# A change to a kernel

A Trainium2 kernel in raw Bass. Each change is traced through the code before it is run; then its result is given, and at the end why.

## The inputs

From the reference program:

~~~python
D_MODEL = 2048
BATCH = 1
SEQ = 256
DEPTH = 2
DEC_BATCH = 1
DEC_SEQ = 32
PAST_LEN = 256
CHUNK = 64
N_MIXERS = 2
N_LRU_LAYERS = (DEPTH + 1) // 2
N_POOL_LAYERS = DEPTH // 2
D_RNN = D_MODEL
LRU_HEADS = 8
LRU_BLOCK = D_RNN // LRU_HEADS
CONV_WIDTH = 4
LRU_C = 8.0
POOL_WINDOWS = (2, 4, 8, 16)
POOL_GROUPS = 4
POOL_GROUP_DIM = D_MODEL // POOL_GROUPS
POOL_STATE = max(POOL_WINDOWS) - 1
MOE_GROUPS = 4
MOE_EXPERTS_PER_GROUP = 4
N_EXPERTS = MOE_GROUPS * MOE_EXPERTS_PER_GROUP
MOE_TOP_K = 2
D_EXPERT = 512
DEEPNORM_ALPHA = (2.0 * DEPTH) ** 0.25
DEEPNORM_BETA = (8.0 * DEPTH) ** -0.25
LN_EPS = 1e-5
kernel_name = "hawk_pool_hmoe_stream_step"
F32 = jnp.float32
~~~

The reference program's inputs, by name, type and shape:

~~~text
x_prompt: float32 [1, 256, 2048]
x_sample: float32 [1, 32, 2048]
state_lru_h: float32 [1, 1, 2048]
state_lru_conv: float32 [1, 1, 3, 2048]
state_pool: float32 [1, 1, 15, 2048]
lru_w_in: float32 [1, 2048, 4096]
lru_conv_w: float32 [1, 4, 2048]
lru_conv_b: float32 [1, 2048]
lru_w_a: float32 [1, 8, 256, 256]
lru_b_a: float32 [1, 8, 256]
lru_w_x: float32 [1, 8, 256, 256]
lru_b_x: float32 [1, 8, 256]
lru_lambda: float32 [1, 2048]
lru_w_out: float32 [1, 2048, 2048]
pool_w: float32 [1, 4, 512, 512]
pool_scale: float32 [1, 2048]
ln_g: float32 [2, 2, 2048]
ln_b: float32 [2, 2, 2048]
moe_router_g_w: float32 [2, 2048, 4]
moe_router_g_b: float32 [2, 4]
moe_router_e_w: float32 [2, 2048, 16]
moe_router_e_b: float32 [2, 16]
moe_w_gate_up: float32 [2, 16, 2048, 1024]
moe_w_down: float32 [2, 16, 512, 2048]
~~~

## The kernel

This version passes the check below. Parts that the changes do not touch are left out, as marked.

~~~python
import numpy as np
import concourse.bass as bass
from concourse import mybir
from contextlib import ExitStack
F32 = mybir.dt.float32
F32R = mybir.dt.float32r
I32 = mybir.dt.int32
ALU = mybir.AluOpType
ACT = mybir.ActivationFunctionType
AX = mybir.AxisListType
D = 2048
KD = D // 128
TP, TS = 256, 32
T = TP + TS
TILES = [(0, 128), (128, 128), (256, 32)]
HEADS = 8
CW = 4
TG = TP + TS + CW - 1
SEAM = TP + CW - 2
UX = TG + CW - 1
NG, NE = 4, 4
FE = 512
KF = FE // 128
W = 96
MORE = T // (W + 1)
PW = 15
PT = TS + PW
ALPHA = 4.0 ** 0.25
EPS = 1e-5
NSLOT, SLOT = 6, 4096
SLOT0 = 4
C_OUT = 3 * HEADS
N_OUT = 8
C_MOE0 = C_OUT + N_OUT
PER_WIN = 24
DN_WIN = 8
C_POOL = C_MOE0 + NG * PER_WIN
C_MOE1 = C_POOL + NG
DONE_MOE0 = C_MOE0
DONE_POOL = DONE_MOE0 + NG * DN_WIN
DONE_MOE1 = DONE_POOL + NG
NPART, PART = 4, 512
PARTS_CHUNK = SLOT // PART
PARTS_GU = 4 * PARTS_CHUNK
PARTS_WIN = NE * PARTS_GU
WINDOW_ORDER = [("gu", 0), ("gu", 1), ("dn", 0), ("gu", 2), ("dn", 1), ("gu", 3), ("dn", 2), ("dn", 3)]
KINDS = [kind for kind, e in WINDOW_ORDER for _ in range(4 if kind == "gu" else 2)]
WINDOW_POS = {we: sum(4 if k == "gu" else 2 for k, _ in WINDOW_ORDER[:i]) for i, we in enumerate(WINDOW_ORDER)}
V_CW, V_CB, V_BA, V_BX, V_LAM, V_LNG, V_LNB, V_SCALE, V_H0, V_CONV0 = 0, 4, 5, 6, 7, 8, 12, 16, 17, 18
def slot_of(n):
    return (n + SLOT0) % NSLOT
def dmas_of(n):
    return 2 if n < C_OUT and n % 3 == 2 else 1
def ready_at(n):
    return 16 * sum(dmas_of(m) for m in range(n % NSLOT, n + 1, NSLOT))
LRU_LINKS = 28
MOE_LINKS = 5
CREDIT = 16
class SelfOrder:
    def __init__(self, eng, sem):
        self.eng, self.sem, self.n, self.i, self.per = eng, sem, 0, None, 0
    def start(self, i, per):
        self.i, self.per, self.n = i, per, 0
    def __call__(self, ins):
        self.n += 1
        ins.then_inc(self.sem, 1)
        self.eng.wait_ge(self.sem, self.n if self.i is None else self.i * self.per + self.n)
    def check(self):
        assert self.n == self.per, (self.n, self.per)
def encoder_step(nc, A, O):
    ctx = ExitStack()
    with ctx:
        def sb(name, shape, dt=F32):
            return ctx.enter_context(nc.sbuf_tensor(name, shape, dt))
        def sem(name):
            return ctx.enter_context(nc.semaphore(name))
        ring = sb("ring", [128, NSLOT, SLOT])
        xT = sb("xT", [128, KD, T])
        z = xT
        xtok = sb("xtok", [128, 3, D])
        arena = sb("arena", [128, 4096])
        prmT = sb("prmT", [128, 24 * KD])
        wrT = sb("wrT", [128, 2, 20, KD])
        brow = sb("brow", [1, 2, 20])
# ... lines 85 to 87 left out
        before = sb("before", [128, 128])
# ... lines 89 to 99 left out
        tiny = sb("tiny", [128, 1])
        mark = sb("mark", [1, 32])
        uext = sb("uext", [128, 2, UX])
        sq = sb("sq", [128, 2, T])
        mean = sb("mean", [128, T])
        rstd = sb("rstd", [128, T])
        nmr = sb("nmr", [128, T])
# ... lines 107 to 124 left out
        ps = ctx.enter_context(nc.psum_tensor("ps", [128, 8, 512], F32))
        def carve(tensor, at, *shape):
            n = int(np.prod(shape))
            v = tensor[:, at:at + n]
            names = " ".join("abc"[:len(shape)])
            kw = {"abc"[i]: s for i, s in enumerate(shape[1:], 1)}
            return v.rearrange(f"p ({names}) -> p {names}", **kw) if len(shape) > 1 else v
        whi = sb("whi", [128, NPART, PART], F32R)
        wlo = sb("wlo", [128, NPART, PART], F32R)
        xhi = sb("xhi", [128, KD, W], F32R)
        xlo = sb("xlo", [128, KD, W], F32R)
        osb = carve(arena, 0, D)
        act = [carve(arena, 2048 + 384 * i, KF, W) for i in range(2)]
        th = carve(arena, 2816, FE)
        P = carve(arena, 3328, 3, W)
        S = carve(arena, 3616, T)
        gslot = carve(arena, 3904, NE)
        prow = carve(sq[:, :, :].rearrange("p a t -> p (a t)"), 0, 3, 128)
        xTf = xT[:, :, :].rearrange("p k t -> p (k t)")
        wbase = [arena, xTf]
        wrow = [(b[0:16, 0:512].rearrange("k (p g) -> k p g", g=4),
                 b[0:16, 512:2560].rearrange("k (p g) -> k p g", g=16)) for b in wbase]
        pstrow = arena[0:120, 2560:2816].rearrange("r (a p) -> r a p", a=2)
        prow_out = arena[0:PT, 0:D]
        UC, GG, GS, TR, TX, AA, TL = [carve(arena, i * 2 * TG, 2, TG) for i in range(7)]
        xtf = xtok[:, :, :].rearrange("p i d -> p (i d)")
        yT = carve(xtf, 0, KD, T)
        PX = PW + TP + PW + TS
# ... lines 153 to 157 left out
        ring_ready = [sem(f"ring_ready{i}") for i in range(NSLOT)]
        chunks_done = sem("chunks_done")
        hi_ready, lo_ready, parts_used = sem("hi_ready"), sem("lo_ready"), sem("parts_used")
# ... lines 161 to 184 left out
        two = range(2)
# ... lines 186 to 192 left out
        aux_full = [sem(f"aux_full{i}") for i in two]
        aux_act = [sem(f"aux_act{i}") for i in two]
        aux_dve = [sem(f"aux_dve{i}") for i in two]
        th_ready = [sem(f"th_ready{i}") for i in two]
        gated = [sem(f"gated{i}") for i in two]
        xhi_ready = [sem(f"xhi_ready{i}") for i in two]
        o_act = [sem(f"o_act{i}") for i in two]
        o_dve = [sem(f"o_dve{i}") for i in two]
        vmoe = [sem(f"vmoe{i}") for i in two]
# ... lines 202 to 212 left out
        def ring_at(n):
            return ring[:, slot_of(n), :]
        block = ctx.enter_context(nc.Block())
        @block.sync
        def _(eng):
# ... lines 218 to 221 left out
            def lru_head(h, hh, it):
                for j in range(3):
# ... lines 224 to 233 left out
                    else:
# ... lines 235 to 237 left out
                        for a, w in enumerate((w_a, w_x)):
                            src = w[bass.ds(h * (256 * 256), 256 * 256)]\
                                .rearrange("(k p j) -> p k j", k=2, p=128)
                            eng.dma_start(dst[:, a * 512:(a + 1) * 512].rearrange("p (k j) -> p k j", k=2), src)\
                               .then_inc(ring_ready[slot_of(n)], 16)
            for hh in range(2):
                lru_head(hh, hh, None)
# ... lines 245 to 248 left out
            for i in range(N_OUT):
                n = C_OUT + i
                eng.wait_ge(chunks_done, n - NSLOT + 1)
                eng.dma_start(ring_at(n).rearrange("p (k c) -> p k c", c=256), w_out[:, :, i * 256:(i + 1) * 256])\
                   .then_inc(ring_ready[slot_of(n)], 16)
            def window_loads(l, group, seq, base, first=False):
                def snap(v):
                    return v if isinstance(v, int) else eng.snap(v)
                n = base
                done = DONE_MOE0 if l == 0 else DONE_MOE1
                for kind, e in WINDOW_ORDER:
                    for c in range(4 if kind == "gu" else 2):
                        w, per_expert, k = (gu_w[l], D * 2 * FE, 4) if kind == "gu" else (dn_w[l], FE * D, 2)
                        at = snap(group * (NE * per_expert) + (e * per_expert + c * 128 * SLOT))
                        p = n - base
                        last = (p - NSLOT) % PER_WIN
                        before_w = 0 if p >= NSLOT else 1
                        upto = KINDS[:last + 1]
                        dn_need = snap(seq * DN_WIN + (done + upto.count("dn") - before_w * DN_WIN))
                        lo_need = snap(seq * PARTS_WIN + (l * NG * PARTS_WIN + CREDIT + PARTS_CHUNK *
                                           (upto.count("gu") - before_w * KINDS.count("gu"))))
                        if first and before_w:
                            eng.wait_ge(chunks_done, snap(seq * DN_WIN + (done - NSLOT + 1 + p)))
                        elif KINDS[last] == "dn":
                            eng.wait_ge(chunks_done, dn_need)
                        else:
                            eng.wait_ge(lo_ready, lo_need)
                        src = w[bass.ds(at, 128 * SLOT)].rearrange("(k p f) -> p k f", k=k, p=128)
                        dst = ring_at(n).rearrange("p (k f) -> p k f", k=k)
                        eng.dma_start(dst, src).then_inc(ring_ready[slot_of(n)], 16)
                        n += 1
            extra = 0
            for l, base in enumerate((C_MOE0, C_MOE1)):
                if l == 1:
                    for g in range(NG):
                        n = C_POOL + g
                        if g < 2:
                            lo_need = eng.snap(extra * PARTS_WIN + (CREDIT + NG * PARTS_WIN - (1 - g) * PARTS_CHUNK))
                            eng.wait_ge(lo_ready, lo_need)
                        else:
                            need = eng.snap(extra * DN_WIN + (DONE_POOL - 4 + (g - 1)))
                            eng.wait_ge(chunks_done, need)
                        eng.dma_start(ring_at(n)[:, 0:2048].rearrange("p (k j) -> p k j", k=4), pool_w[g])\
                           .then_inc(ring_ready[slot_of(n)], 16)
                window_loads(l, 0, extra, base, first=True)
                with eng.Fori(1, NG) as w:
# ... lines 295 to 328 left out
        def _(eng):
# ... lines 330 to 337 left out
            def rows(v, src):
                r0, q = (v % 8) * KD, v // 8
                eng.dma_start(prow[r0:r0 + src.shape[0], q, :], src).then_inc(prm_in, 16)
# ... lines 341 to 414 left out
            def layer_norm(n, vec):
                for k in range(KD):
                    if n in (0, 2):
                        eng.wait_ge(z_ready[n], k + 1)
                    elif k == 0:
                        eng.wait_ge(zall[n], 1)
                    if k >= 2:
                        eng.wait_ge(sq_used[n], k - 1)
                    eng.activation(sq[:, k % 2, :], z[:, k, :], ACT.Square).then_inc(sq_ready[n], 1)
                eng.wait_ge(var_ready[n], 1)
                eng.activation(rstd[:, :], rstd[:, :], ACT.Sqrt).then_inc(std_ready[n], 1)
                for k in range(KD):
                    if k % 4 == 0:
                        eng.wait_ge(norm_q[n], k // 4 + 1)
                    g, b = (V_LNG + vec) * KD + k, (V_LNB + vec) * KD + k
                    eng.activation(xT[:, k, :], z[:, k, :], ACT.Identity, scale=prmT[:, g:g + 1],
                                   bias=prmT[:, b:b + 1]).then_inc(x_ready[n], 1)
            def moe(l):
# ... lines 433 to 438 left out
                if l == 0:
                    eng.wait_ge(cstT_full, 1)
                    eng.activation(cstT[:, :], ps[:, 2, 0:128], ACT.Copy).then_inc(cstT_ready, 1)
                    eng.wait_ge(cstT_ready, 1)
                    dst = [O["lru_conv_prompt"][0, 0, k] for k in range(3)] + [O["lru_conv_sample"][0, 0, k] for k in range(3)]
# ... lines 444 to 446 left out
                eng.wait_ge(route_ready[l], 1)
                n_win = eng.value_load(route_i[0:1, l, 0:1], min_val=NG, max_val=NG + MORE)
                base = C_MOE0 if l == 0 else C_MOE1
                done = DONE_MOE0 if l == 0 else DONE_MOE1
                with eng.Fori(0, n_win) as w:
                    seq = w if l == 0 else w + act_extra[0]
                    def high_parts(e, part):
                        n0 = base + WINDOW_POS["gu", e]
                        for q in part:
                            n, at = n0 + q // PARTS_CHUNK, q % PARTS_CHUNK
                            if at == 0:
                                eng.wait_ge(ring_ready[slot_of(n)], seq * 64 + ready_at(n))
                            eng.wait_ge(parts_used, seq * PARTS_WIN + ((l * NG + 0) * PARTS_WIN + e * PARTS_GU + q + 1))
                            eng.activation(whi[:, q % NPART, :], ring_at(n)[:, at * PART:(at + 1) * PART], ACT.Copy)\
                               .then_inc(hi_ready, 1)
                    def transposed(e):
                        eng.wait_ge(aux_full[l], w * 26 + (7 + e))
                        eng.activation(act[e % 2][:, :, :].rearrange("p f w -> p (f w)"), ps[:, 6 + e % 2, 0:KF * W],
                                       ACT.Copy).then_inc(aux_act[l], 1)
                    high_parts(0, range(NPART))
                    eng.wait_ge(aux_full[l], w * 26 + 1)
                    eng.activation(S[0:W, :], ps[0:W, 6, 0:T], ACT.Copy).then_inc(aux_act[l], 1)
                    eng.wait_ge(aux_full[l], w * 26 + 2)
                    eng.activation(gslot[0:W, :], ps[0:W, 7, 0:NE], ACT.Copy, scale=0.5).then_inc(aux_act[l], 1)
                    for q in range(4):
                        eng.wait_ge(aux_full[l], w * 26 + (3 + q))
                        eng.activation(xhi[:, 4 * q:4 * q + 4, :],
                                       ps[:, 6 + q % 2, 0:4 * W].rearrange("p (k w) -> p k w", k=4), ACT.Copy)\
                           .then_inc(xhi_ready[l], 1)
                    for e in range(NE):
                        high_parts(e, range(NPART if e == 0 else 0, PARTS_GU))
                        if e >= 1:
                            transposed(e - 1)
                        eng.wait_ge(parts_used, seq * PARTS_WIN + (l * NG * PARTS_WIN + NPART + (e + 1) * PARTS_GU))
                        eng.activation(th[0:W, :], ps[0:W, 0, :], ACT.Tanh, scale=0.5).then_inc(th_ready[l], 1)
                    transposed(3)
                    eng.wait_ge(chunks_done, seq * DN_WIN + (done + DN_WIN))
                    for b in range(2):
                        last = eng.activation(osb[0:W, b * 512:(b + 1) * 512], ps[0:W, 2 + b, :], ACT.Copy)
                    last.then_inc(o_act[l], 1)
                if l == 0:
                    act_extra.append(eng.snap(n_win - NG))
# ... lines 489 to 506 left out
        def _(eng):
# ... lines 508 to 585 left out
            def layer_norm(n):
                for k in range(KD):
                    eng.wait_ge(sq_ready[n], k + 1)
                    mm(ps[:, 6, 0:T], onesd[:, :], sq[:, k % 2, :], start=(k == 0), stop=(k == KD - 1))\
                        .then_inc(sq_used[n], 1)
                eng.wait_ge(zsum_ready[n], 1)
                mm(ps[:, 7, 0:T], onesd[:, :], zsum[:, :], start=True, stop=True).then_inc(stat_done[n], 1)
            def moe(l):
# ... lines 594 to 620 left out
                n_win = eng.value_load(route_i[0:1, l, 0:1], min_val=NG, max_val=NG + MORE)
                with eng.Fori(0, n_win) as w:
                    seq = w if l == 0 else w + pe_extra[0]
                    def gate_up(e, chunks):
                        if chunks[0] == 0:
                            eng.wait_ge(gated[l], w * 4 + (e + 1))
                        for c in chunks:
                            if e == 0:
                                eng.wait_ge(aux_dve[l], w * 20 + (3 + c))
                            for q in range(c * PARTS_CHUNK, (c + 1) * PARTS_CHUNK):
                                k, half, buf = q // 2, q % 2, q % NPART
                                eng.wait_ge(lo_ready, seq * PARTS_WIN + (l * NG * PARTS_WIN + CREDIT + e * PARTS_GU + q + 1))
                                o = ps[0:W, half, :]
                                mm(o, xhi[:, k, :], whi[:, buf, :], start=(k == 0), stop=False)
                                mm(o, xlo[:, k, :], whi[:, buf, :], start=False, stop=False)
                                mm(o, xhi[:, k, :], wlo[:, buf, :], start=False, stop=(k == KD - 1))\
                                    .then_inc(parts_used, 1)
                    def transpose_act(e):
                        eng.wait_ge(gated[l], w * 4 + (e + 2))
                        if e < 2:
                            eng.wait_ge(aux_dve[l], w * 20 + (5 + e))
                        else:
                            eng.wait_ge(aux_act[l], w * 6 + (1 + e))
                        for f in range(KF):
                            last = nc.tensor.transpose(ps[:, 6 + e % 2, f * W:(f + 1) * W],
                                                       th[0:W, f * 128:(f + 1) * 128], ident[0:W, 0:W])
                        last.then_inc(aux_full[l], 1)
                    def down(e, chunks):
                        if chunks[0] == 0:
                            eng.wait_ge(aux_act[l], w * 6 + (3 + e))
                            if e == 0:
                                eng.wait_ge(o_act[l], w + 1)
                                eng.wait_ge(o_dve[l], w + 1)
                        for c in chunks:
                            n = base + WINDOW_POS["dn", e] + c
                            eng.wait_ge(ring_ready[slot_of(n)], seq * 64 + ready_at(n))
                            wv = ring_at(n).rearrange("p (k f) -> p k f", k=2)
                            for kk in range(2):
                                for j in range(4):
                                    last = mm(ps[0:W, 2 + j, :], act[e % 2][:, 2 * c + kk, :],
                                              wv[:, kk, j * 512:(j + 1) * 512],
                                              start=(e == 0 and c == 0 and kk == 0),
                                              stop=(e == 3 and c == 1 and kk == 1))
                            last.then_inc(chunks_done, 1)
                    eng.wait_ge(P_ready[l], w + 1)
                    eng.wait_ge(aux_dve[l], w * 20 + 1)
                    for i, (t0, m) in enumerate(TILES):
                        last = nc.tensor.transpose(ps[0:W, 6, t0:t0 + m], P[0:m, i, :], ident[0:m, 0:m])
                    last.then_inc(aux_full[l], 1)
                    eng.wait_ge(aux_dve[l], w * 20 + 2)
                    for i in range(3):
                        last = mm(ps[0:W, 7, 0:NE], P[:, i, :], gate4[:, i, :], start=(i == 0), stop=(i == 2))
                    last.then_inc(aux_full[l], 1)
                    for q in range(4):
                        if q < 2:
                            eng.wait_ge(aux_act[l], w * 6 + (1 + q))
                        else:
                            eng.wait_ge(aux_dve[l], w * 20 + (1 + q))
                        for b in range(4):
                            k = 4 * q + b
                            for i in range(3):
                                last = mm(ps[:, 6 + q % 2, b * W:(b + 1) * W], xtok[:, i, k * 128:(k + 1) * 128],
                                          P[:, i, :], start=(i == 0), stop=(i == 2))
                        last.then_inc(aux_full[l], 1)
                    gate_up(0, range(4))
                    for e in range(3):
                        gate_up(e + 1, range(3))
                        transpose_act(e)
                        gate_up(e + 1, range(3, 4))
                        if e < 2:
                            down(e, range(2))
                    down(2, range(1))
                    transpose_act(3)
                    down(2, range(1, 2))
                    down(3, range(2))
                    eng.wait_ge(o_act[l], w + 2)
                    eng.wait_ge(o_dve[l], w + 2)
                    for j in range(KD):
                        if j < 2:
                            eng.wait_ge(aux_act[l], w * 6 + (5 + j))
                        else:
                            eng.wait_ge(aux_dve[l], w * 20 + (5 + j))
                        mm(ps[:, 6 + j % 2, 0:T], osb[0:W, j * 128:(j + 1) * 128], S[0:W, :], start=True, stop=True)\
                            .then_inc(aux_full[l], 1)
                if l == 0:
                    pe_extra.append(eng.snap(n_win - NG))
# ... lines 707 to 735 left out
        def _(eng):
            V = nc.vector
            link = SelfOrder(eng, vself)
            TS_, TT_, STT = V.tensor_scalar, V.tensor_tensor, V.scalar_tensor_tensor
# ... lines 740 to 754 left out
            def signal(s, n=1):
                marks.append(0)
                c = len(marks)
                V.memset(mark[0:1, c:c + 1], 0.0).then_inc(s, n)
# ... lines 759 to 803 left out
                    def prm(v, b):
                        return prmT[:, bass.ds(h * 2 + (b + v * KD), 1)]
# ... lines 806 to 850 left out
            def layer_norm(n):
                V.tensor_reduce(zsum[:, :], z[:, :, :].rearrange("p k t -> p t k"), AX.X, ALU.add)\
                    .then_inc(zsum_ready[n], 1)
                eng.wait_ge(stat_done[n], 1)
                link(V.tensor_copy(mean[:, :], ps[:, 7, 0:T]))
                link(TT_(nmr[:, :], mean[:, :], mean[:, :], ALU.mult))
                link(STT(nmr[:, :], ps[:, 6, 0:T], EPS, nmr[:, :], ALU.add, ALU.subtract))
                TS_(rstd[:, :], nmr[:, :], EPS * 0.5, None, ALU.max).then_inc(var_ready[n], 1)
                eng.wait_ge(std_ready[n], 1)
                link(V.reciprocal(rstd[:, :], rstd[:, :]))
                link(STT(nmr[:, :], mean[:, :], -1.0, rstd[:, :], ALU.mult, ALU.mult))
                for q in range(4):
                    zq = z[:, 4 * q:4 * q + 4, :]
                    link(TT_(zq, zq, rstd[:, :].unsqueeze(1).to_broadcast([128, 4, T]), ALU.mult))
                    TT_(zq, zq, nmr[:, :].unsqueeze(1).to_broadcast([128, 4, T]), ALU.add).then_inc(norm_q[n], 1)
            def bc(v, n):
                return v.to_broadcast([128, 3, n])
            def first_max(out, v, m, tmp, tmp1):
                link(V.tensor_reduce(m[:, :, 0], v[:, :, :], AX.X, ALU.max))
                link(TT_(tmp[:, :, :], v[:, :, :], bc(m[:, :, :], 4), ALU.is_equal))
                fw = firstw[:, :].unsqueeze(1).to_broadcast([128, 3, 4])
                link(TT_(tmp[:, :, :], tmp[:, :, :], fw, ALU.mult))
                link(V.tensor_reduce(tmp1[:, :, 0], tmp[:, :, :], AX.X, ALU.max))
                link(TT_(out[:, :, :], tmp[:, :, :], bc(tmp1[:, :, :], 4), ALU.is_equal))
            def moe(l):
# ... lines 876 to 945 left out
                def one_hot():
                    for i in range(3):
                        ins = TS_(P[:, i, :], iota_f[:, 0:W], slotno[:, i, :], None, ALU.is_equal)
                    return ins.then_inc(P_ready[l], 1)
                one_hot()
                eng.wait_ge(ax_ready[l], KD)
                eng.wait_ge(route_ready[l], 1)
                n_win = eng.value_load(route_i[0:1, l, 0:1], min_val=NG, max_val=NG + MORE)
                base = C_MOE0 if l == 0 else C_MOE1
                done = DONE_MOE0 if l == 0 else DONE_MOE1
                with eng.Fori(0, n_win) as w:
                    seq = w if l == 0 else w + dve_extra[0]
                    lk = SelfOrder(eng, vmoe[l])
                    lk.start(w, MOE_LINKS)
                    def low_parts(e, part):
                        n0 = base + WINDOW_POS["gu", e]
                        for q in part:
                            n, at = n0 + q // PARTS_CHUNK, q % PARTS_CHUNK
                            eng.wait_ge(hi_ready, seq * PARTS_WIN + (l * NG * PARTS_WIN + e * PARTS_GU + q + 1))
                            TT_(wlo[:, q % NPART, :], ring_at(n)[:, at * PART:(at + 1) * PART],
                                whi[:, q % NPART, :].bitcast(F32), ALU.subtract).then_inc(lo_ready, 1)
                    low_parts(0, range(NPART))
                    for q in range(4):
                        eng.wait_ge(xhi_ready[l], w * 4 + (q + 1))
                        TT_(xlo[:, 4 * q:4 * q + 4, :], ps[:, 6 + q % 2, 0:4 * W].rearrange("p (k w) -> p k w", k=4),
                            xhi[:, 4 * q:4 * q + 4, :].bitcast(F32), ALU.subtract).then_inc(aux_dve[l], 1)
                    for e in range(NE):
                        low_parts(e, range(NPART if e == 0 else 0, PARTS_GU))
                        eng.wait_ge(th_ready[l], w * 4 + (e + 1))
                        lk(STT(th[0:W, :], th[0:W, :], 1.0, ps[0:W, 0, :], ALU.add, ALU.mult))
                        if e == 0:
                            eng.wait_ge(aux_act[l], w * 6 + 2)
                        STT(th[0:W, :], th[0:W, :], gslot[0:W, e:e + 1], ps[0:W, 1, :], ALU.mult, ALU.mult)\
                            .then_inc(gated[l], 1)
                    lk(TS_(slotno[:, :, :], slotno[:, :, :], -float(W), None, ALU.add))
                    one_hot()
                    eng.wait_ge(P_ready[l], w + 2)
                    eng.wait_ge(chunks_done, seq * DN_WIN + (done + DN_WIN))
                    for b in range(2, 4):
                        ins = V.tensor_copy(osb[0:W, b * 512:(b + 1) * 512], ps[0:W, 2 + b, :])
                    ins.then_inc(o_dve[l], 1)
                    for j in range(KD):
                        eng.wait_ge(aux_full[l], w * 26 + (11 + j))
                        TT_(z[:, j, :], z[:, j, :], ps[:, 6 + j % 2, 0:T], ALU.add).then_inc(aux_dve[l], 1)
                    lk.check()
                signal(zall[1 + 2 * l], 1)
                eng.wait_ge(zall[1 + 2 * l], 1)
                if l == 0:
                    dve_extra.append(eng.snap(n_win - NG))
            def pool_add(g, extra):
                eng.wait_ge(pst_full, g + 1)
                link(TS_(z[:, 4 * g:4 * g + 4, :], xT[:, 4 * g:4 * g + 4, :], ALPHA, None, ALU.mult))
                eng.wait_ge(chunks_done, extra * DN_WIN + (DONE_POOL + g + 1))
                for b in range(4):
                    k = 4 * g + b
                    c = V_SCALE * KD + k
                    STT(z[:, k, :], ps[:, b, 0:T], prmT[:, c:c + 1], z[:, k, :], ALU.mult, ALU.add)\
                        .then_inc(z_ready[2], 1)
# ... lines 1004 to 1010 left out
            for g in range(NG):
# ... lines 1012 to 1032 left out
                    .then_inc(pool_diff, 1)
                eng.wait_ge(pool_diff, g + 1)
                if g >= 1:
                    pool_add(g - 1, dve_extra[0])
            pool_add(NG - 1, dve_extra[0])
            eng.wait_ge(z_ready[2], KD)
            layer_norm(2)
            link(V.memset(xtok[:, 2, :], 0.0))
# ... lines 1041 to 1043 left out
_INS = ["x_prompt", "x_sample", "state_lru_h", "state_lru_conv", "state_pool", "lru_w_in", "lru_conv_w", "lru_conv_b",
        "lru_w_a", "lru_b_a", "lru_w_x", "lru_b_x", "lru_lambda", "lru_w_out", "pool_w", "pool_scale", "ln_g", "ln_b",
        "moe_router_g_w", "moe_router_g_b", "moe_router_e_w", "moe_router_e_b", "moe_w_gate_up", "moe_w_down"]
_OUTS = [("y_prompt", (1, TP, D)), ("y_sample", (1, TS, D)), ("lru_h_prompt", (1, 1, D)),
         ("lru_conv_prompt", (1, 1, CW - 1, D)), ("pool_prompt", (1, 1, PW, D)), ("lru_h_sample", (1, 1, D)),
         ("lru_conv_sample", (1, 1, CW - 1, D)), ("pool_sample", (1, 1, PW, D))]
def kernel(**inputs):
    import concourse.bacc as bacc
    from concourse.bass_utils import run_bass_kernel_spmd as run
    nc = bacc.Bacc("TRN2", target_bir_lowering=False, num_devices=1)
    arrays = {f"in_{name}": np.ascontiguousarray(inputs[name]) for name in _INS}
    A = {name: nc.dram_tensor(f"in_{name}", arrays[f"in_{name}"].shape, F32, kind="ExternalInput").ap() for name in _INS}
    O = {name: nc.dram_tensor(f"out_{name}", shape, F32, kind="ExternalOutput").ap() for name, shape in _OUTS}
    encoder_step(nc, A, O)
    r = run(nc, [arrays], core_ids=[0])
    return tuple(r.results[0][f"out_{name}"] for name, _ in _OUTS)
~~~

## The check

Each version is built for the chip and then run in the instruction-level simulator with its race detector on. The run must end, and the outputs must be finite and agree with the reference within bounds. A version can fail by a data race, a semaphore race, a deadlock, NaN or inf, wrong values, a read of memory that it has not written, or a refusal by the build. The simulator fills memory that was never written with NaN and refuses most reads of bytes that still belong to an earlier tile.

## Change 1, to the kernel above

~~~diff
--- before.py
+++ after.py
@@ -33,19 +33,21 @@
 N_OUT = 8
 C_MOE0 = C_OUT + N_OUT
 PER_WIN = 24
-DN_WIN = 8
 C_POOL = C_MOE0 + NG * PER_WIN
 C_MOE1 = C_POOL + NG
-DONE_MOE0 = C_MOE0
-DONE_POOL = DONE_MOE0 + NG * DN_WIN
-DONE_MOE1 = DONE_POOL + NG
 NPART, PART = 4, 512
 PARTS_CHUNK = SLOT // PART
-PARTS_GU = 4 * PARTS_CHUNK
-PARTS_WIN = NE * PARTS_GU
+PARTS_WIN = PER_WIN * PARTS_CHUNK
 WINDOW_ORDER = [("gu", 0), ("gu", 1), ("dn", 0), ("gu", 2), ("dn", 1), ("gu", 3), ("dn", 2), ("dn", 3)]
-KINDS = [kind for kind, e in WINDOW_ORDER for _ in range(4 if kind == "gu" else 2)]
-WINDOW_POS = {we: sum(4 if k == "gu" else 2 for k, _ in WINDOW_ORDER[:i]) for i, we in enumerate(WINDOW_ORDER)}
+CHUNKS_OF = {"gu": 4, "dn": 2}
+WINDOW_POS = {we: sum(CHUNKS_OF[k] for k, _ in WINDOW_ORDER[:i]) for i, we in enumerate(WINDOW_ORDER)}
+WINDOW_PARTS = [(kind, e, q) for kind, e in WINDOW_ORDER for q in range(CHUNKS_OF[kind] * PARTS_CHUNK)]
+GU_END = [(WINDOW_POS["gu", e] + CHUNKS_OF["gu"]) * PARTS_CHUNK for e in range(NE)]
+SILU_AT = {end + NPART - 1: e for e, end in enumerate(GU_END)}
+TRANSPOSE_AT = {end + PARTS_CHUNK: e for e, end in enumerate(GU_END)}
+ACT_AT = {end + PARTS_CHUNK + NPART - 1: e for e, end in enumerate(GU_END)}
+def gate_bank(e):
+    return 2 if e == 0 else 0
 V_CW, V_CB, V_BA, V_BX, V_LAM, V_LNG, V_LNB, V_SCALE, V_H0, V_CONV0 = 0, 4, 5, 6, 7, 8, 12, 16, 17, 18
 def slot_of(n):
     return (n + SLOT0) % NSLOT
@@ -55,7 +57,7 @@
     return 16 * sum(dmas_of(m) for m in range(n % NSLOT, n + 1, NSLOT))
 LRU_LINKS = 28
 MOE_LINKS = 5
-CREDIT = 16
+CREDIT = NSLOT * PARTS_CHUNK
 class SelfOrder:
     def __init__(self, eng, sem):
         self.eng, self.sem, self.n, self.i, self.per = eng, sem, 0, None, 0
@@ -78,7 +80,7 @@
         xT = sb("xT", [128, KD, T])
         z = xT
         xtok = sb("xtok", [128, 3, D])
-        arena = sb("arena", [128, 4096])
+        arena = sb("arena", [128, 12 * TG])
         prmT = sb("prmT", [128, 24 * KD])
         wrT = sb("wrT", [128, 2, 20, KD])
         brow = sb("brow", [1, 2, 20])
@@ -100,7 +102,8 @@
         tiny = sb("tiny", [128, 1])
         mark = sb("mark", [1, 32])
         uext = sb("uext", [128, 2, UX])
-        sq = sb("sq", [128, 2, T])
+        sqm = sb("sqm", [128, 2 * TG])
+        sq = sqm[:, 0:2 * T].rearrange("p (a t) -> p a t", a=2)
         mean = sb("mean", [128, T])
         rstd = sb("rstd", [128, T])
         nmr = sb("nmr", [128, T])
@@ -133,20 +136,22 @@
         wlo = sb("wlo", [128, NPART, PART], F32R)
         xhi = sb("xhi", [128, KD, W], F32R)
         xlo = sb("xlo", [128, KD, W], F32R)
+        acthi = sb("acthi", [128, 2, KF * W], F32R)
+        actlo = sb("actlo", [128, 2, KF * W], F32R)
         osb = carve(arena, 0, D)
-        act = [carve(arena, 2048 + 384 * i, KF, W) for i in range(2)]
-        th = carve(arena, 2816, FE)
-        P = carve(arena, 3328, 3, W)
-        S = carve(arena, 3616, T)
-        gslot = carve(arena, 3904, NE)
-        prow = carve(sq[:, :, :].rearrange("p a t -> p (a t)"), 0, 3, 128)
+        th = carve(arena, 2048, FE)
+        P = carve(arena, 2560, 3, W)
+        S = carve(arena, 2848, T)
+        gslot = carve(arena, 3136, NE)
+        prow = carve(sqm, 0, 3, 128)
         xTf = xT[:, :, :].rearrange("p k t -> p (k t)")
         wbase = [arena, xTf]
         wrow = [(b[0:16, 0:512].rearrange("k (p g) -> k p g", g=4),
                  b[0:16, 512:2560].rearrange("k (p g) -> k p g", g=16)) for b in wbase]
         pstrow = arena[0:120, 2560:2816].rearrange("r (a p) -> r a p", a=2)
         prow_out = arena[0:PT, 0:D]
-        UC, GG, GS, TR, TX, AA, TL = [carve(arena, i * 2 * TG, 2, TG) for i in range(7)]
+        UC, GG, GS, TR, TX, AA = [carve(arena, i * 2 * TG, 2, TG) for i in range(6)]
+        TL = carve(sqm, 0, 2, TG)
         xtf = xtok[:, :, :].rearrange("p i d -> p (i d)")
         yT = carve(xtf, 0, KD, T)
         PX = PW + TP + PW + TS
@@ -195,6 +200,7 @@
         aux_dve = [sem(f"aux_dve{i}") for i in two]
         th_ready = [sem(f"th_ready{i}") for i in two]
         gated = [sem(f"gated{i}") for i in two]
+        actlo_ready = [sem(f"actlo_ready{i}") for i in two]
         xhi_ready = [sem(f"xhi_ready{i}") for i in two]
         o_act = [sem(f"o_act{i}") for i in two]
         o_dve = [sem(f"o_dve{i}") for i in two]
@@ -251,28 +257,23 @@
                 eng.wait_ge(chunks_done, n - NSLOT + 1)
                 eng.dma_start(ring_at(n).rearrange("p (k c) -> p k c", c=256), w_out[:, :, i * 256:(i + 1) * 256])\
                    .then_inc(ring_ready[slot_of(n)], 16)
+            def parts_before(l, p):
+                return CREDIT + l * NG * PARTS_WIN + p * PARTS_CHUNK
             def window_loads(l, group, seq, base, first=False):
                 def snap(v):
                     return v if isinstance(v, int) else eng.snap(v)
                 n = base
-                done = DONE_MOE0 if l == 0 else DONE_MOE1
                 for kind, e in WINDOW_ORDER:
-                    for c in range(4 if kind == "gu" else 2):
+                    for c in range(CHUNKS_OF[kind]):
                         w, per_expert, k = (gu_w[l], D * 2 * FE, 4) if kind == "gu" else (dn_w[l], FE * D, 2)
                         at = snap(group * (NE * per_expert) + (e * per_expert + c * 128 * SLOT))
                         p = n - base
-                        last = (p - NSLOT) % PER_WIN
-                        before_w = 0 if p >= NSLOT else 1
-                        upto = KINDS[:last + 1]
-                        dn_need = snap(seq * DN_WIN + (done + upto.count("dn") - before_w * DN_WIN))
-                        lo_need = snap(seq * PARTS_WIN + (l * NG * PARTS_WIN + CREDIT + PARTS_CHUNK *
-                                           (upto.count("gu") - before_w * KINDS.count("gu"))))
-                        if first and before_w:
-                            eng.wait_ge(chunks_done, snap(seq * DN_WIN + (done - NSLOT + 1 + p)))
-                        elif KINDS[last] == "dn":
-                            eng.wait_ge(chunks_done, dn_need)
+                        if first and l == 0 and p < NSLOT:
+                            eng.wait_ge(chunks_done, n - NSLOT + 1)
+                        elif first and 2 <= p < NSLOT:
+                            eng.wait_ge(chunks_done, C_MOE0 + (p - 1))
                         else:
-                            eng.wait_ge(lo_ready, lo_need)
+                            eng.wait_ge(lo_ready, snap(seq * PARTS_WIN + parts_before(l, p - NSLOT + 1)))
                         src = w[bass.ds(at, 128 * SLOT)].rearrange("(k p f) -> p k f", k=k, p=128)
                         dst = ring_at(n).rearrange("p (k f) -> p k f", k=k)
                         eng.dma_start(dst, src).then_inc(ring_ready[slot_of(n)], 16)
@@ -282,12 +283,8 @@
                 if l == 1:
                     for g in range(NG):
                         n = C_POOL + g
-                        if g < 2:
-                            lo_need = eng.snap(extra * PARTS_WIN + (CREDIT + NG * PARTS_WIN - (1 - g) * PARTS_CHUNK))
-                            eng.wait_ge(lo_ready, lo_need)
-                        else:
-                            need = eng.snap(extra * DN_WIN + (DONE_POOL - 4 + (g - 1)))
-                            eng.wait_ge(chunks_done, need)
+                        need = eng.snap(extra * PARTS_WIN + parts_before(1, g - NSLOT + 1))
+                        eng.wait_ge(lo_ready, need)
                         eng.dma_start(ring_at(n)[:, 0:2048].rearrange("p (k j) -> p k j", k=4), pool_w[g])\
                            .then_inc(ring_ready[slot_of(n)], 16)
                 window_loads(l, 0, extra, base, first=True)
@@ -447,23 +444,18 @@
                 eng.wait_ge(route_ready[l], 1)
                 n_win = eng.value_load(route_i[0:1, l, 0:1], min_val=NG, max_val=NG + MORE)
                 base = C_MOE0 if l == 0 else C_MOE1
-                done = DONE_MOE0 if l == 0 else DONE_MOE1
                 with eng.Fori(0, n_win) as w:
                     seq = w if l == 0 else w + act_extra[0]
-                    def high_parts(e, part):
-                        n0 = base + WINDOW_POS["gu", e]
-                        for q in part:
-                            n, at = n0 + q // PARTS_CHUNK, q % PARTS_CHUNK
-                            if at == 0:
-                                eng.wait_ge(ring_ready[slot_of(n)], seq * 64 + ready_at(n))
-                            eng.wait_ge(parts_used, seq * PARTS_WIN + ((l * NG + 0) * PARTS_WIN + e * PARTS_GU + q + 1))
-                            eng.activation(whi[:, q % NPART, :], ring_at(n)[:, at * PART:(at + 1) * PART], ACT.Copy)\
-                               .then_inc(hi_ready, 1)
-                    def transposed(e):
-                        eng.wait_ge(aux_full[l], w * 26 + (7 + e))
-                        eng.activation(act[e % 2][:, :, :].rearrange("p f w -> p (f w)"), ps[:, 6 + e % 2, 0:KF * W],
-                                       ACT.Copy).then_inc(aux_act[l], 1)
-                    high_parts(0, range(NPART))
+                    parts0 = l * NG * PARTS_WIN + NPART
+                    def high_part(i):
+                        n, at = base + i // PARTS_CHUNK, i % PARTS_CHUNK
+                        if at == 0:
+                            eng.wait_ge(ring_ready[slot_of(n)], seq * 64 + ready_at(n))
+                        eng.wait_ge(parts_used, seq * PARTS_WIN + (parts0 - NPART + i + 1))
+                        eng.activation(whi[:, i % NPART, :], ring_at(n)[:, at * PART:(at + 1) * PART], ACT.Copy)\
+                           .then_inc(hi_ready, 1)
+                    for i in range(NPART):
+                        high_part(i)
                     eng.wait_ge(aux_full[l], w * 26 + 1)
                     eng.activation(S[0:W, :], ps[0:W, 6, 0:T], ACT.Copy).then_inc(aux_act[l], 1)
                     eng.wait_ge(aux_full[l], w * 26 + 2)
@@ -473,14 +465,19 @@
                         eng.activation(xhi[:, 4 * q:4 * q + 4, :],
                                        ps[:, 6 + q % 2, 0:4 * W].rearrange("p (k w) -> p k w", k=4), ACT.Copy)\
                            .then_inc(xhi_ready[l], 1)
-                    for e in range(NE):
-                        high_parts(e, range(NPART if e == 0 else 0, PARTS_GU))
-                        if e >= 1:
-                            transposed(e - 1)
-                        eng.wait_ge(parts_used, seq * PARTS_WIN + (l * NG * PARTS_WIN + NPART + (e + 1) * PARTS_GU))
-                        eng.activation(th[0:W, :], ps[0:W, 0, :], ACT.Tanh, scale=0.5).then_inc(th_ready[l], 1)
-                    transposed(3)
-                    eng.wait_ge(chunks_done, seq * DN_WIN + (done + DN_WIN))
+                    for i in range(NPART, PARTS_WIN):
+                        if i in SILU_AT:
+                            e = SILU_AT[i]
+                            eng.wait_ge(parts_used, seq * PARTS_WIN + (parts0 + GU_END[e]))
+                            eng.activation(th[0:W, :], ps[0:W, gate_bank(e), :], ACT.Tanh, scale=0.5)\
+                               .then_inc(th_ready[l], 1)
+                        if i in ACT_AT:
+                            e = ACT_AT[i]
+                            eng.wait_ge(aux_full[l], w * 26 + (7 + e))
+                            eng.activation(acthi[:, e % 2, :], ps[:, 6 + e % 2, 0:KF * W], ACT.Copy)\
+                               .then_inc(aux_act[l], 1)
+                        high_part(i)
+                    eng.wait_ge(parts_used, seq * PARTS_WIN + (parts0 + PARTS_WIN))
                     for b in range(2):
                         last = eng.activation(osb[0:W, b * 512:(b + 1) * 512], ps[0:W, 2 + b, :], ACT.Copy)
                     last.then_inc(o_act[l], 1)
@@ -621,47 +618,16 @@
                 n_win = eng.value_load(route_i[0:1, l, 0:1], min_val=NG, max_val=NG + MORE)
                 with eng.Fori(0, n_win) as w:
                     seq = w if l == 0 else w + pe_extra[0]
-                    def gate_up(e, chunks):
-                        if chunks[0] == 0:
-                            eng.wait_ge(gated[l], w * 4 + (e + 1))
-                        for c in chunks:
-                            if e == 0:
-                                eng.wait_ge(aux_dve[l], w * 20 + (3 + c))
-                            for q in range(c * PARTS_CHUNK, (c + 1) * PARTS_CHUNK):
-                                k, half, buf = q // 2, q % 2, q % NPART
-                                eng.wait_ge(lo_ready, seq * PARTS_WIN + (l * NG * PARTS_WIN + CREDIT + e * PARTS_GU + q + 1))
-                                o = ps[0:W, half, :]
-                                mm(o, xhi[:, k, :], whi[:, buf, :], start=(k == 0), stop=False)
-                                mm(o, xlo[:, k, :], whi[:, buf, :], start=False, stop=False)
-                                mm(o, xhi[:, k, :], wlo[:, buf, :], start=False, stop=(k == KD - 1))\
-                                    .then_inc(parts_used, 1)
                     def transpose_act(e):
                         eng.wait_ge(gated[l], w * 4 + (e + 2))
                         if e < 2:
                             eng.wait_ge(aux_dve[l], w * 20 + (5 + e))
                         else:
-                            eng.wait_ge(aux_act[l], w * 6 + (1 + e))
+                            eng.wait_ge(actlo_ready[l], w * 4 + (e - 1))
                         for f in range(KF):
                             last = nc.tensor.transpose(ps[:, 6 + e % 2, f * W:(f + 1) * W],
                                                        th[0:W, f * 128:(f + 1) * 128], ident[0:W, 0:W])
                         last.then_inc(aux_full[l], 1)
-                    def down(e, chunks):
-                        if chunks[0] == 0:
-                            eng.wait_ge(aux_act[l], w * 6 + (3 + e))
-                            if e == 0:
-                                eng.wait_ge(o_act[l], w + 1)
-                                eng.wait_ge(o_dve[l], w + 1)
-                        for c in chunks:
-                            n = base + WINDOW_POS["dn", e] + c
-                            eng.wait_ge(ring_ready[slot_of(n)], seq * 64 + ready_at(n))
-                            wv = ring_at(n).rearrange("p (k f) -> p k f", k=2)
-                            for kk in range(2):
-                                for j in range(4):
-                                    last = mm(ps[0:W, 2 + j, :], act[e % 2][:, 2 * c + kk, :],
-                                              wv[:, kk, j * 512:(j + 1) * 512],
-                                              start=(e == 0 and c == 0 and kk == 0),
-                                              stop=(e == 3 and c == 1 and kk == 1))
-                            last.then_inc(chunks_done, 1)
                     eng.wait_ge(P_ready[l], w + 1)
                     eng.wait_ge(aux_dve[l], w * 20 + 1)
                     for i, (t0, m) in enumerate(TILES):
@@ -682,22 +648,37 @@
                                 last = mm(ps[:, 6 + q % 2, b * W:(b + 1) * W], xtok[:, i, k * 128:(k + 1) * 128],
                                           P[:, i, :], start=(i == 0), stop=(i == 2))
                         last.then_inc(aux_full[l], 1)
-                    gate_up(0, range(4))
-                    for e in range(3):
-                        gate_up(e + 1, range(3))
-                        transpose_act(e)
-                        gate_up(e + 1, range(3, 4))
-                        if e < 2:
-                            down(e, range(2))
-                    down(2, range(1))
-                    transpose_act(3)
-                    down(2, range(1, 2))
-                    down(3, range(2))
+                    for i, (kind, e, q) in enumerate(WINDOW_PARTS):
+                        if i in TRANSPOSE_AT:
+                            transpose_act(TRANSPOSE_AT[i])
+                        if kind == "gu":
+                            k, half = q // 2, q % 2
+                            o = ps[0:W, gate_bank(e) + half, :]
+                            hi, lo = xhi[:, k, :], xlo[:, k, :]
+                            start, stop = k == 0, k == KD - 1
+                            if e == 0 and q == 0:
+                                eng.wait_ge(o_act[l], w + 1)
+                                eng.wait_ge(o_dve[l], w + 1)
+                            elif q == 0:
+                                eng.wait_ge(gated[l], w * 4 + (1 if e == 1 else e + 1))
+                            if e == 0 and q % 8 == 0:
+                                eng.wait_ge(aux_dve[l], w * 20 + (3 + q // 8))
+                        else:
+                            f, j = q // 4, q % 4
+                            o = ps[0:W, 2 + j, :]
+                            hi, lo = (a[:, e % 2, f * W:(f + 1) * W] for a in (acthi, actlo))
+                            start, stop = e == 0 and f == 0, e == NE - 1 and f == KF - 1
+                            if q == 0:
+                                eng.wait_ge(actlo_ready[l], w * 4 + (e + 1))
+                        eng.wait_ge(lo_ready, seq * PARTS_WIN + (l * NG * PARTS_WIN + CREDIT + i + 1))
+                        mm(o, hi, whi[:, i % NPART, :], start=start, stop=False)
+                        mm(o, lo, whi[:, i % NPART, :], start=False, stop=False)
+                        mm(o, hi, wlo[:, i % NPART, :], start=False, stop=stop).then_inc(parts_used, 1)
                     eng.wait_ge(o_act[l], w + 2)
                     eng.wait_ge(o_dve[l], w + 2)
                     for j in range(KD):
                         if j < 2:
-                            eng.wait_ge(aux_act[l], w * 6 + (5 + j))
+                            eng.wait_ge(actlo_ready[l], w * 4 + (3 + j))
                         else:
                             eng.wait_ge(aux_dve[l], w * 20 + (5 + j))
                         mm(ps[:, 6 + j % 2, 0:T], osb[0:W, j * 128:(j + 1) * 128], S[0:W, :], start=True, stop=True)\
@@ -952,35 +933,41 @@
                 eng.wait_ge(route_ready[l], 1)
                 n_win = eng.value_load(route_i[0:1, l, 0:1], min_val=NG, max_val=NG + MORE)
                 base = C_MOE0 if l == 0 else C_MOE1
-                done = DONE_MOE0 if l == 0 else DONE_MOE1
                 with eng.Fori(0, n_win) as w:
                     seq = w if l == 0 else w + dve_extra[0]
                     lk = SelfOrder(eng, vmoe[l])
                     lk.start(w, MOE_LINKS)
-                    def low_parts(e, part):
-                        n0 = base + WINDOW_POS["gu", e]
-                        for q in part:
-                            n, at = n0 + q // PARTS_CHUNK, q % PARTS_CHUNK
-                            eng.wait_ge(hi_ready, seq * PARTS_WIN + (l * NG * PARTS_WIN + e * PARTS_GU + q + 1))
-                            TT_(wlo[:, q % NPART, :], ring_at(n)[:, at * PART:(at + 1) * PART],
-                                whi[:, q % NPART, :].bitcast(F32), ALU.subtract).then_inc(lo_ready, 1)
-                    low_parts(0, range(NPART))
+                    def low_part(i):
+                        n, at = base + i // PARTS_CHUNK, i % PARTS_CHUNK
+                        eng.wait_ge(hi_ready, seq * PARTS_WIN + (l * NG * PARTS_WIN + i + 1))
+                        TT_(wlo[:, i % NPART, :], ring_at(n)[:, at * PART:(at + 1) * PART],
+                            whi[:, i % NPART, :].bitcast(F32), ALU.subtract).then_inc(lo_ready, 1)
+                    for i in range(NPART):
+                        low_part(i)
                     for q in range(4):
                         eng.wait_ge(xhi_ready[l], w * 4 + (q + 1))
                         TT_(xlo[:, 4 * q:4 * q + 4, :], ps[:, 6 + q % 2, 0:4 * W].rearrange("p (k w) -> p k w", k=4),
                             xhi[:, 4 * q:4 * q + 4, :].bitcast(F32), ALU.subtract).then_inc(aux_dve[l], 1)
-                    for e in range(NE):
-                        low_parts(e, range(NPART if e == 0 else 0, PARTS_GU))
-                        eng.wait_ge(th_ready[l], w * 4 + (e + 1))
-                        lk(STT(th[0:W, :], th[0:W, :], 1.0, ps[0:W, 0, :], ALU.add, ALU.mult))
-                        if e == 0:
-                            eng.wait_ge(aux_act[l], w * 6 + 2)
-                        STT(th[0:W, :], th[0:W, :], gslot[0:W, e:e + 1], ps[0:W, 1, :], ALU.mult, ALU.mult)\
-                            .then_inc(gated[l], 1)
+                    for i in range(NPART, PARTS_WIN):
+                        if i in SILU_AT:
+                            e = SILU_AT[i]
+                            hg, hv = ps[0:W, gate_bank(e), :], ps[0:W, gate_bank(e) + 1, :]
+                            eng.wait_ge(th_ready[l], w * 4 + (e + 1))
+                            lk(STT(th[0:W, :], th[0:W, :], 1.0, hg, ALU.add, ALU.mult))
+                            if e == 0:
+                                eng.wait_ge(aux_act[l], w * 6 + 2)
+                            STT(th[0:W, :], th[0:W, :], gslot[0:W, e:e + 1], hv, ALU.mult, ALU.mult)\
+                                .then_inc(gated[l], 1)
+                        if i in ACT_AT:
+                            e = ACT_AT[i]
+                            eng.wait_ge(aux_act[l], w * 6 + (3 + e))
+                            TT_(actlo[:, e % 2, :], ps[:, 6 + e % 2, 0:KF * W], acthi[:, e % 2, :].bitcast(F32),
+                                ALU.subtract).then_inc(actlo_ready[l], 1)
+                        low_part(i)
                     lk(TS_(slotno[:, :, :], slotno[:, :, :], -float(W), None, ALU.add))
                     one_hot()
                     eng.wait_ge(P_ready[l], w + 2)
-                    eng.wait_ge(chunks_done, seq * DN_WIN + (done + DN_WIN))
+                    eng.wait_ge(parts_used, seq * PARTS_WIN + (l * NG * PARTS_WIN + NPART + PARTS_WIN))
                     for b in range(2, 4):
                         ins = V.tensor_copy(osb[0:W, b * 512:(b + 1) * 512], ps[0:W, 2 + b, :])
                     ins.then_inc(o_dve[l], 1)
@@ -992,10 +979,10 @@
                 eng.wait_ge(zall[1 + 2 * l], 1)
                 if l == 0:
                     dve_extra.append(eng.snap(n_win - NG))
-            def pool_add(g, extra):
+            def pool_add(g):
                 eng.wait_ge(pst_full, g + 1)
                 link(TS_(z[:, 4 * g:4 * g + 4, :], xT[:, 4 * g:4 * g + 4, :], ALPHA, None, ALU.mult))
-                eng.wait_ge(chunks_done, extra * DN_WIN + (DONE_POOL + g + 1))
+                eng.wait_ge(chunks_done, C_MOE0 + g + 1)
                 for b in range(4):
                     k = 4 * g + b
                     c = V_SCALE * KD + k
@@ -1033,8 +1020,8 @@
                     .then_inc(pool_diff, 1)
                 eng.wait_ge(pool_diff, g + 1)
                 if g >= 1:
-                    pool_add(g - 1, dve_extra[0])
-            pool_add(NG - 1, dve_extra[0])
+                    pool_add(g - 1)
+            pool_add(NG - 1)
             eng.wait_ge(z_ready[2], KD)
             layer_norm(2)
             link(V.memset(xtok[:, 2, :], 0.0))
~~~

### Trace

1. Hunks in order.
 - Constants: `DN_WIN`, the `DONE_*` names and `KINDS` go; `PARTS_WIN` becomes 24*8 = 192, covering down chunks too; the position maps and `gate_bank` are added; `CREDIT` becomes 48.
 - Buffers: `arena` becomes 12*291 = 3492 floats; `sqm` (582 floats) holds `sq`, `prow` and `TL`; `acthi`, `actlo` and `actlo_ready` are added; `th`, `P`, `S`, `gslot` move.
 - Sync queue: window and pool loads wait on `lo_ready`, except some first loads on `chunks_done`.
 - ScalarE: one run of 192 high parts, with tanh and `acthi` copies at marked indices.
 - TensorE: one run of 192 parts; down uses three split matmuls; expert 0 gate/up moves to banks 2 and 3.
 - VectorE: 192 low parts, plus `actlo`.
 - `pool_add` waits for `C_MOE0 + g + 1`.

2. Layout. `th` covers 2048..2560, `P` 2560..2848, `S` 2848..3136 and `gslot` 3136..3140, all below 3492. `UC` to `AA` end at 6*582 = 3492. Per-partition growth is 6144 + 24 - 2416 = 3752 bytes; the total cannot be formed, since buffers are left out. `TL` over `prow` and `sq`, and the use of `pstrow`, depend on left-out lines, so nothing is concluded there.

3. Indices. `GU_END` is 32, 64, 112, 160. Silu sits at 35, 67, 115, 163, transposes at 40, 72, 120, 168, and activation copies at 43, 75, 123, 171. Down experts occupy 64..79, 112..127, 160..175 and 176..191. A down chunk viewed with `k=2` has 8 parts of 512, and `f, j = q // 4, q % 4` addresses them in that order.

4. Can the three engines block each other at part 40? TensorE waits `gated >= w*4 + 2` there. ScalarE's tanh at 35 needs parts through 31 used, which TensorE has done; VectorE then gates before low part 35. TensorE uses 32..39 and transposes. ScalarE at 43 has produced high parts through 42 and waits only for that transpose. No cycle arises; the same offsets hold at 72, 120 and 168.

5. PSUM reuse. Expert 0 writes banks 2 and 3 after `o_act` and `o_dve` reach w+1. Down 0 overwrites bank 2 at part 64 after `actlo_ready >= w*4 + 1`, which follows both gating reads. Expert 1 takes banks 0 and 1 after the former window's last gating; expert 2 at part 80 waits for `gated` w*4+3, after expert 1. The first writes in each group carry `start`, which the Trainium skill's PSUM page says clears the bits of the whole bank on the written quadrants; the expert 0 group is closed and read by then. The banks are ordered.

6. Activation buffers. `acthi[:, 0]` is rewritten at 123; high part 122 needed `parts_used` to cover part 118, beyond down 0's last part 79. Expert 3 rewrites half 1 at 171, after high part 170 required part 166, beyond 127. `actlo` follows `aux_act`. Closed. Bank 6 reuse by the final matmuls waits `actlo_ready` w*4+3 (expert 2), and bank 7 w*4+4 (expert 3): both hold.

7. Credits. `parts_used` needs i+1 for part i, so a starting 4 lets parts 0..3 through, the form used before. `lo_ready` starts at `CREDIT`, in a left-out line; the smallest wait is 48 - 40 = 8, nonnegative.

8. Ring loads, layer 0. p = 0 waits `chunks_done` 32 - 5 = 27, the release of chunk 26, and p = 5 waits 32. At p = 6 the wait is `parts_before(0, 1)` = 48 + 8, chunk 0 split. At window 1, p = 0 the wait is 192 + 48 - 40 = 200 = 48 + 152, chunks 0..18 of window 0, and chunk 18 is the one six earlier. Low parts read the ring after the matching high part, so their completion frees the slot.

9. Pool loads, taking extra = 0. Chunk g replaces in-window chunk 18+g of the last layer 0 window. g = 0 waits 48 + 768 - 40 = 776, or 728 parts = 91 chunks, exactly through index 72 + 18. g = 3 waits 48 + 768 - 16 = 800, 752 parts = 94 chunks, through in-window chunk 21. Correct.

10. Is the same formula right for layer 1's first loads, when four pool chunks lie between? `C_MOE1` = 132, slot (132+4)%6 = 4. The previous occupant is chunk 126 = 32 + 72 + 22, slot 130%6 = 4: in-window chunk 22, down expert 3. Its low parts end at 768 - 8 = 760 split parts, a count of 808 with credit. For p = 0, the branch `first and l == 0` is false and `2 <= p` is false, so the wait is `parts_before(l, p - NSLOT + 1)` = `parts_before(1, -5)` = 776. That was already met by pool load g = 0. p = 1 waits 784, while its slot 5 holds chunk 23, freed only at 816.

11. Does anything earlier on the sync queue close the gap? `window_loads(l, 0, extra, base, first=True)` follows the pool loop directly; the strongest earlier wait is 800 at g = 3, covering chunk 21 only. Then p = 0 issues `eng.dma_start(dst, src)` into slot 4. ScalarE reads that slot as high parts 176..183 and VectorE as low parts 176..183, but count 800 proves only part 175. With at most `NPART` = 4 high buffers ahead of TensorE, much of chunk 22 and all of chunk 23 may be unread. Nonzero extra shifts both sides by 192*extra, and 24 chunks is a multiple of 6 slots, so the gap remains.

12. The removed wait was `chunks_done` at done - 6 + 1 + p, which for layer 1 p = 0 required chunk 22 consumed; nothing replaces it. The remaining loads hold: p = 2 waits `chunks_done` 33, the first pool chunk; p = 6 waits 768 + 8 + 48, chunk 0 of layer 1. `pool_add` waits 33..36, matching 32 plus the pool increments, whose lines are left out.

13. Weighing. The early DMA writes slots 4 and 5 beside ScalarE and VectorE reads with no order between them, on every schedule. The `ring_ready` increments of old and new loads may also mix, and wrong weights could follow, but the unordered ring access is the direct fault. The forecast is a data race on the ring at the start of layer 1's loads.

Verdict before the run: it fails with a data race (chance of passing: 4 in 100).

### Result

The version failed with a data race.

~~~text
RaceCondition: Single-core race (core 0)
WRITE(ring) without proper synchronization with prior op READ(ring) which is DVE instruction #1244, but this WRITE is only synchronized with DVE instructions through #1243. The current op is SDMA packets on HWDGE queue of SP (qSPDynamicHW) engines 0,1,2,3,4,5,6,7,8,9,10,11,12,13,14,15 (#143 on engine 0).
Prior Instruction I-8817 : DVE TensorTensor wait:S[hi_ready]>=R[DVE_tmp_8814] out=[dt.float32r@wlo_set:[[2048, 128], [1, 512]]] in=[dt.float32@ring_set+16384:[[24576, 128], [1, 512]], dt.float32@whi_set:[[2048, 128], [1, 512]]] op=AluOpType.subtract  update:S[lo_ready]++1
Current Instruction I-647 :  SP DMACopy wait:S[lo_ready]>=R[SP_tmp_630] out=[dt.float32@ring_set+16384:[[24576, 128], [1024, 4], [1, 1024]]] in=[dt.float32@in_moe_w_gate_up_set+33554432:[[1024, 128], [131072, 4], [1, 1024]]] queue=qSPDynamicHW mode=Copy oob_is_err=True cce_op=AluOpType.bypass single_packet=False ant_dge_precooked=True  update:S[ring_ready4]+=16
~~~

## Trying a fix

Steps 10 to 12 found this: I-647 is layer 1's p = 0 load into slot 4 (`ring_set+16384`), and DVE #1244, I-8817, reads that slot. A repair can make p = 0 and p = 1 wait for `lo_ready` 808 and 816, plus extra windows.

~~~diff
--- before.py
+++ after.py
@@ -271,4 +271,6 @@
                         if first and l == 0 and p < NSLOT:
                             eng.wait_ge(chunks_done, n - NSLOT + 1)
+                        elif first and p < 2:
+                            eng.wait_ge(lo_ready, snap(seq * PARTS_WIN + parts_before(l, p + NG - NSLOT + 1)))
                         elif first and 2 <= p < NSLOT:
                             eng.wait_ge(chunks_done, C_MOE0 + (p - 1))
~~~

`parts_before(1, p - 1)` gives 808 and 816 before the shift by `seq`, the counts after chunks 22 and 23 are split. VectorE reaches 816 within layer 0, without layer 1's loads, so no deadlock follows. Layer 0 takes the earlier branch, and p = 2 to 5 keep their pool counts. The risk is a fault later in layer 1 that the race hid, above all where left-out lines seed semaphores or hand over PSUM banks 2 and 3; layer 0 already ran the same window code. Chance of passing: 88 in 100.

The patched version passed the check.

The run confirms that the waits at 808 and 816, shifted by `seq`, end the race; the patched version was not run on a chip. It cures the fault: each of the two loads waits for the last split of its slot's previous chunk and for no later one. It gives up only the unsafe early loads. Raising the wait of the `g` = 3 pool load to 816 would also order them, but would hold that load back needlessly.

## Why change 1 failed

The rule comes from the code: a ring load must wait for the last reader of its slot's previous chunk, and across the pool loads the distance in split parts is no longer six chunks, since those four chunks add nothing to `lo_ready`. A VectorE low part follows its ScalarE high part, so its count covers both readers. Before the change, `chunks_done` at `done - NSLOT + 1 + p` protected these loads.

A chip would be exposed too: the Trainium skill's architecture overview calls unsynchronised concurrent access to the same memory a real hazard. Whether weights would be corrupted there was not tested.

The trace in hindsight. The forecast was right, and by the true cause. Steps 10 and 11 decided it, and they hold.

Step 7 is false in "the smallest wait is 48 - 40 = 8": layer 0's first six loads wait on `chunks_done`, so the first ring load waiting on `lo_ready` is `p` 6, with 48 + 8 = 56. The verdict does not rest on it.

Step 13's mixing of `ring_ready` increments was not shown by a run; the waits of the patched version remove that overlap also. The ScalarE read is exposed as well, though the message names only DVE. Steps 2, 7 and 12 touch left-out lines, and each says so.

To carry over. When a ring's slot-release waits move to a counter that only some chunks advance, recompute the first loads after each uncounted run of chunks: find each slot's previous occupant and check that the load's wait, or an earlier wait on the same queue, reaches its last read.
